# A change to a kernel

A Trainium2 kernel in raw Bass. Each change is traced through the code before it is run; then its result is given, and at the end why.

## The inputs

From the reference program:

~~~python
D_MODEL = 1024
BATCH = 1
SEQ = 256
DEPTH = 2
CHUNK = 64
N_MIXERS = 2
GLA_HEADS = 4
GLA_DK = D_MODEL // 2
GLA_DV = D_MODEL
GLA_DK_HEAD = GLA_DK // GLA_HEADS
GLA_DV_HEAD = GLA_DV // GLA_HEADS
GLA_GATE_RANK = 16
GLA_GATE_TAU = 16.0
GLA_IN_WIDTH = 2 * GLA_DK + 2 * GLA_DV + GLA_GATE_RANK
ATT_HEADS = 16
ATT_HEAD_DIM = D_MODEL // ATT_HEADS
LEFT_CHUNKS = 8
BAND = (LEFT_CHUNKS + 1) * CHUNK
MAX_REL = 128
N_REL = 2 * MAX_REL + 1
D_FF = 4 * D_MODEL
DEEPNORM_ALPHA = (2.0 * DEPTH) ** 0.25
DEEPNORM_BETA = (8.0 * DEPTH) ** -0.25
LN_EPS = 1e-5
RMS_EPS = 1e-6
NEG_INF = -1e30
N_GLA_LAYERS = (DEPTH + 1) // 2
N_ATT_LAYERS = DEPTH // 2
DEPTH_2 = 1
POOL_WIDTH = D_MODEL // 2
POOL_GROUPS = 4
POOL_GROUP_DIM = POOL_WIDTH // POOL_GROUPS
POOL_WINDOWS = (2, 4, 8, 16)
N_HEADS = 8
HEAD_DIM = 64
ATTN_WIDTH = N_HEADS * HEAD_DIM
ROT_DIM = HEAD_DIM // 4
ROPE_THETA = 500000.0
IDX_HEADS = 8
IDX_DIM = 64
TOPK_MAX = 256
Q_BLOCK = 128
N_BRANCH = 2
D_FF_2 = 2816
def setup_inputs(seed=0):
    out = dict(first_inputs(seed))
    for name, value in second_inputs(seed + 1).items():
        if name != "x":
            out[name + "_2"] = value
    return out
def setup_inputs(seed=0):
    import zlib
    import numpy as np
    out = dict(_drawn_inputs(seed))
    spreads = {}
    factors = {'gla_b_gk': 4.377,
     'gla_g_norm': 6.865,
     'att_b_in': 4.776,
     'att_rel_bias': 4.151,
     'conv_b_2': 4.264}
    for name, (base, spread) in spreads.items():
        noise = np.random.default_rng([zlib.crc32(name.encode()), seed]).standard_normal(out[name].shape)
        drawn = base * np.exp(spread * noise) if base else spread * noise
        out[name] = __import__('jax').numpy.asarray(drawn.astype(out[name].dtype))
    for name, factor in factors.items():
        out[name] = (out[name] * factor).astype(out[name].dtype)
    return out
~~~

## The kernel

This version passes the check below. Parts that the changes do not touch are left out, as marked.

~~~python
from contextlib import ExitStack
import numpy as np
import concourse.bass as bass
from concourse import mybir
F32 = mybir.dt.float32
F32R = mybir.dt.float32r
I32 = mybir.dt.int32
ACT = mybir.ActivationFunctionType
ALU = mybir.AluOpType
AX = mybir.AxisListType
P = 128
D = 1024
KT = D // P
S = 256
# ... lines 15 to 25 left out
TAKEN = -3e38
POOL_WINDOWS = (2, 4, 8, 16)
ATT2_H = 8
IDX_H = 8
# ... lines 30 to 35 left out
N_RAW, N_SPLIT, N_ADA_RING = 3, 3, 3
ADA_COLS = 6 * D
ADA_CHUNKS = KT * ADA_COLS // CW
HALF = 512
# ... lines 40 to 61 left out
USES += ["mv0", "mv1", "idx", "iq0", "iq1", "mq0", "mq1", "mk0", "mk1", "pu0", "pu1"]
USES += ["gate0", "gate1", "gate2", "gate3", "gate4", "pool0", "gate5", "pool1", "gate6", "gate7"]
USES += [f"cv{i}" for i in range(FT2)]
W = {name: i for i, name in enumerate(USES)}
# ... lines 66 to 68 left out
VEC_PARTS = [("c", KT), ("b_ada", DEPTH * 48), ("ln_g", 4 * KT), ("ln_b", 4 * KT), ("b_gk", 4),
             ("g_norm", 8), ("att_b", 24), ("pool_scale", 4), ("norm_mix", 8), ("norm_ffn", 8),
             ("conv_b", 2 * FT2), ("conv_w", 3 * 2 * FT2), ("norm_final", 8)]
VEC = {}
_at = 0
for _name, _n in VEC_PARTS:
    VEC[_name] = _at
# ... lines 76 to 82 stand in the diff
        self.sem, self.n = sem, 0
    def of(self, ins):
        ins.then_inc(self.sem, 1)
        self.n += 1
        return self.n
def build(nc, weights, ada, vecs, x_in, x_rows, ln_rows, final_row, w_gk2, rel_bias, pool_w, rope, pool_count, out):
    with ExitStack() as ctx:
# ... lines 90 to 99 left out
        weight_hi = [sb(f"weight_hi{i}", [P, CW], F32R) for i in range(N_SPLIT)]
        weight_lo = []
        for i in range(N_SPLIT):
# ... lines 103 to 112 left out
        act_hi = sb("act_hi", [P, KT, S], F32R)
        act_lo = sb("act_lo", [P, KT, S], F32R)
        vec = sb("vec", [P, N_VEC])
        mods.append(sb("mods1", [P, 48]))
        norm_scale = sb("norm_scale", [P, 2, KT])
# ... lines 118 to 146 left out
        ps = ctx.enter_context(nc.psum_tensor("ps", [P, 8, 512], F32))
        work = [ps[:, b, :] for b in range(2)]
        y_acc = ps[:, 2:6, :].rearrange("p a (b n) -> p (a b) n", b=2)
        def v_of(name, n=0):
            return vec[:, VEC[name] + n:VEC[name] + n + 1]
# ... lines 152 to 155 left out
        def bank(w):
            return work[w % 2]
# ... lines 158 to 161 left out
        def turned_tile(at, t, k):
            if at in BY_HALF:
                return ps[:, TURN_BANKS[at][2 * t + k // 4], k % 4 * P:(k % 4 + 1) * P]
            return ps[:, TURN_BANKS[at][k // 2], k % 2 * S + t * P:k % 2 * S + (t + 1) * P]
        def turned_pair(at, k):
            return ps[:, TURN_BANKS[at][k // 2], k % 2 * S:(k % 2 + 1) * S]
# ... lines 168 to 268 left out
        MLPS = ((D_FF // 256, 2, J_MLP0, "up0_", 0), (D_FF // 256, 2, J_MLP1, "up1_", 16), (FT2, 1, J_CONV, "cv", 32))
        def up_chunk(m, i):
            n = MLPS[m][0]
            return MLPS[m][2] + (2 * n - 4 if i == n - 1 else max(2 * i - 1, 0))
        def up_use(m, i):
            return W[f"{MLPS[m][3]}{i}"]
# ... lines 275 to 287 left out
        hi_full = [sem(f"hi_full{i}") for i in range(N_SPLIT)]
        lo_full = [sem(f"lo_full{i}") for i in range(N_SPLIT)]
        chunk_done = sem("chunk_done")
# ... lines 291 to 294 left out
        scale_in, hi_in, cast_in, lo_in, x_in_place = (sem(n) for n in ("scale_in", "hi_in", "cast_in", "lo_in", "x_in_place"))
        c_exp, c_done, c_summed, c_row_in, y_bank, normed, act_normed, shift_in, x_turned, v_done, ss_in, var_in, row_pow, full_in = (
            sem(n) for n in ("c_exp", "c_done", "c_summed", "c_row_in", "y_bank", "normed", "act_normed", "shift_in", "x_turned", "v_done", "ss_in", "var_in", "row_pow", "full_in"))
# ... lines 298 to 325 left out
        TAILS = ((J_OUT0 + 2, J_OUT0 + 3), (down_chunk(0, 14), down_chunk(0, 15)), (J_OUT1 + 2, J_OUT1 + 3),
                 (down_chunk(1, 14), down_chunk(1, 15)), (J_OUT2 + 2, J_OUT2 + 3),
                 (down_chunk(2, FT2 - 2), down_chunk(2, FT2 - 1)))
        ROOT_AT, SHIFT_AT = (0, 2, 4, 6, 10, 12), (0, 2, 4)
        def y_ready(at, t, n):
            if t == n == 1:
                return chunk_done, TAILS[at][1] + 1
# ... lines 333 to 338 stand in the diff
            return act_normed, 3 * at + (3 if t else n + 1)
        def sync_program(e):
            e.dma_start(vec[:, :], vecs).then_inc(vec_in, 16)
            e.dma_start(dev[:, :, :], x_in).then_inc(x_arrived, 16)
            e.dma_start(g_w2[:, :], w_gk2).then_inc(w2_in, 16)
            for j, size in enumerate(SIZES):
                if j < N_RAW:
                    e.wait_ge(ada_used, (1, 3, 5)[j])
                else:
                    e.wait_ge(lo_full[j % N_SPLIT], (j - N_RAW) // N_SPLIT + 1)
# ... lines 349 to 356 left out
        def tensor_program(e):
            def mm(o, a, b, start=False):
                return e.matmul(o, a, b, start=start, stop=False, skip_group_check=True)
            def products(j, outs, m_hi, m_lo, nk, wide, fresh, token_major):
                wh = weight_hi[j % N_SPLIT][:, 0:nk * wide].rearrange("p (k n) -> p k n", k=nk)
                wl = weight_lo[j % N_SPLIT][:, 0:nk * wide].rearrange("p (k n) -> p k n", k=nk)
                def at(n, k):
                    c = slice(n * P, (n + 1) * P)
                    start = fresh and k == 0 and outs[n][1] not in [b for _, b in outs[:n]]
                    if token_major:
                        a, al, b, bl = m_hi[:, k, c], m_lo[:, k, c], wh[:, k, :], wl[:, k, :]
                        return outs[n][0], (a, b), (al, b), (a, bl), start
                    a, al, b, bl = wh[:, k, c], wl[:, k, c], m_hi[:, k, :], m_lo[:, k, :]
                    return outs[n][0], (a, b), (a, bl), (al, b), start
                return at
            def chunk(j, outs, m_hi, m_lo, nk=KT, wide=256, ready=None):
                at = products(j, outs, m_hi, m_lo, nk, wide, True, False)
                e.wait_ge(hi_full[j % N_SPLIT], j // N_SPLIT + 1)
                for n in range(len(outs)):
                    for k in range(nk):
                        o, one, two, _, start = at(n, k)
                        if ready and n == 0:
                            e.wait_ge(*ready(k))
                        mm(o, *one, start=start)
                        mm(o, *two)
                e.wait_ge(lo_full[j % N_SPLIT], j // N_SPLIT + 1)
                for n in range(len(outs)):
                    for k in range(nk):
# ... lines 385 to 404 stand in the diff
                ts, c = slice(t * P, (t + 1) * P), slice(n * HALF, (n + 1) * HALF)
                for k in range(nk):
                    b = w[:, k, c]
                    if lo and j in MOVED and k == nk - 1 and n == 1:
                        b = weight_lo[j % N_SPLIT][:, nk * D - HALF + ASIDE:nk * D + ASIDE]
                    last = mm(y_of(at, t, n), m_hi[:, k0 + k, ts], b, start=fresh and not lo and k == 0)
                    if not lo:
                        mm(y_of(at, t, n), m_lo[:, k0 + k, ts], w[:, k, c])
                return last
            def row_half(j, at, t, m_hi, m_lo, k0, nk, fresh):
                e.wait_ge(hi_full[j % N_SPLIT], j // N_SPLIT + 1)
                for n in range(2):
                    rows_of(j, at, t, n, m_hi, m_lo, k0, nk, fresh, False)
                e.wait_ge(lo_full[j % N_SPLIT], j // N_SPLIT + 1)
# ... lines 419 to 421 left out
            def row_chunk(j, at, m_hi, m_lo, k0, nk, fresh):
                e.wait_ge(hi_full[j % N_SPLIT], j // N_SPLIT + 1)
# ... lines 424 to 426 left out
                e.wait_ge(lo_full[j % N_SPLIT], j // N_SPLIT + 1)
# ... lines 428 to 430 left out
                last.then_inc(chunk_done, 1)
            def tail(at, inputs, nk, between=None):
                (one, a_hi, a_lo, a0), (two, b_hi, b_lo, b0) = inputs
                j1, j2 = TAILS[at]
                e.wait_ge(*one)
# ... lines 436 to 438 left out
                e.wait_ge(*two)
                e.wait_ge(hi_full[j2 % N_SPLIT], j2 // N_SPLIT + 1)
                for n in range(2):
                    rows_of(j2, at, 0, n, b_hi, b_lo, b0, nk, False, False)
                    if n == 0:
                        e.wait_ge(lo_full[j2 % N_SPLIT], j2 // N_SPLIT + 1)
                    rows_of(j2, at, 0, n, b_hi, b_lo, b0, nk, False, True).then_inc(y_bank, 1)
                for n in range(2):
                    rows_of(j1, at, 1, n, a_hi, a_lo, a0, nk, False, False)
                    last = rows_of(j1, at, 1, n, a_hi, a_lo, a0, nk, False, True)
                    if n:
                        last.then_inc(chunk_done, 1)
                    rows_of(j2, at, 1, n, b_hi, b_lo, b0, nk, False, False)
                    rows_of(j2, at, 1, n, b_hi, b_lo, b0, nk, False, True).then_inc(chunk_done if n else y_bank, 1)
            def last_tail(inputs):
                (one, a_hi, a_lo), (two, b_hi, b_lo) = inputs
                j1, j2 = TAILS[5]
                e.wait_ge(*one)
# ... lines 457 to 459 left out
                e.wait_ge(*two)
                e.wait_ge(hi_full[j2 % N_SPLIT], j2 // N_SPLIT + 1)
                for n in range(2):
                    rows_of(j2, 5, 0, n, b_hi, b_lo, 0, 1, False, False)
                    if n == 0:
                        e.wait_ge(lo_full[j2 % N_SPLIT], j2 // N_SPLIT + 1)
                    rows_of(j2, 5, 0, n, b_hi, b_lo, 0, 1, False, True).then_inc(y_bank, 1)
                rows_of(j1, 5, 1, 1, a_hi, a_lo, 0, 1, False, False)
                rows_of(j1, 5, 1, 1, a_hi, a_lo, 0, 1, False, True).then_inc(chunk_done, 1)
                for n in range(2):
                    rows_of(j2, 5, 1, n, b_hi, b_lo, 0, 1, False, False)
                    rows_of(j2, 5, 1, n, b_hi, b_lo, 0, 1, False, True).then_inc(chunk_done if n else y_bank, 1)
            def turn(at, t):
                for n in range(2):
                    e.wait_ge(*rows_normed(at, t, n))
                    for k in range(4 * n, 4 * n + 4):
                        last = e.matmul(turned_tile(at, t, k), dev_rows[:, t, k * P:(k + 1) * P], ident[:, :],
                                        is_transpose=True, start=True, stop=True, skip_group_check=True)
                    last.then_inc(x_turned, 1)
            def v_half(j, t, w, ready=None, turn_at=None):
                ts = slice(t * P, (t + 1) * P)
                e.wait_ge(*emptied(w))
                for c in range(2):
                    wh, wl = (x[(j + c) % N_SPLIT][:, 0:CW].rearrange("p (k n) -> p k n", k=4) for x in (weight_hi, weight_lo))
                    if turn_at and turn_at[1] == 2 * c:
                        turn(turn_at[0], 1)
                    e.wait_ge(hi_full[(j + c) % N_SPLIT], (j + c) // N_SPLIT + 1)
                    for k in range(4):
                        if ready:
                            e.wait_ge(*ready(4 * c + k))
                        mm(bank(w), act_hi[:, 4 * c + k, ts], wh[:, k, :], start=(c == k == 0))
                        mm(bank(w), act_lo[:, 4 * c + k, ts], wh[:, k, :])
                    e.wait_ge(lo_full[(j + c) % N_SPLIT], (j + c) // N_SPLIT + 1)
                    for k in range(4):
                        last = mm(bank(w), act_hi[:, 4 * c + k, ts], wl[:, k, :])
                    if t:
                        last.then_inc(chunk_done, 1)
                if t == 0:
                    last.then_inc(v_done, 1)
            def keep_busy(use, n):
                e.wait_ge(*emptied(W[use]))
                for _ in range(n):
                    e.matmul(bank(W[use])[:, 0:P], ones_sq[:, :], ident[:, :], start=True, stop=True, skip_group_check=True)
            def mixer_values(j):
# ... lines 504 to 515 stand in the diff
                    for k in range(4):
                        last = mm(bank(W[f"mv{t}"]), act_hi[:, 4 * c + k, ts], ws[c][1][:, k, :])
                    return last
                e.wait_ge(*emptied(W["mv0"]))
# ... lines 520 to 531 stand in the diff
                return [(bank(w)[:, i * S:(i + 1) * S], w % 2) for i in range(n)]
            def y_tiles(first, n):
                return [(y_acc[:, first + i, :], 2 + (first + i) // 2) for i in range(n)]
            def project(j, w):
                e.wait_ge(*emptied(w))
                chunk(j, work_tiles(w), act_hi, act_lo)
            def first_mods(f):
# ... lines 539 to 543 left out
                for x in range(2):
                    c = slice(x * P, (x + 1) * P)
                    for k in range(U_ROWS, KT):
                        mm(ps[:, 6 + f % 2, c], raw[:, k, c], c_act[:, k:k + 1].broadcast_to([P, P]),
                           start=(x == 0 and k == U_ROWS))
                e.wait_ge(ada_used, f + 1)
                for x in range(2):
                    last = mm(ps[:, 6 + f % 2, x * P:(x + 1) * P], ada_acc[:, (2 * f + x) * P:(2 * f + x + 1) * P], ones_sq[:, :])
                last.then_inc(u_summed, 1)
            def first_chunk(j, outs, wide, tiles):
                at = products(j, outs, act_hi, act_lo, KT, wide, True, False)
                e.wait_ge(hi_full[j], 1)
                e.wait_ge(lo_full[j], 1)
                for k in tiles:
                    e.wait_ge(lo_in, LO_U + k + 1)
                    for n in range(len(outs)):
                        o, one, two, three, start = at(n, k)
# ... lines 561 to 579 left out
            for j, outs, wide, _ in first:
                first_chunk(j, outs, wide, (KT - 1,)).then_inc(chunk_done, 1)
# ... lines 582 to 634 left out
            def gla_turn(h):
                if h:
                    e.wait_ge(lo_in, LO_GLA + 2 * h)
# ... lines 638 to 646 left out
            def out0_half(i, t):
                e.wait_ge(lo_in, LO_GLA + 2 * i + 2)
# ... lines 649 to 675 left out
            out0_half(0, 1).then_inc(chunk_done, 1)
# ... lines 677 to 680 left out
            out0_half(1, 1).then_inc(chunk_done, 1)
            gla_turn(3)
            tail(0, [((lo_in, LO_GLA + 2 * h + 2), gla_hi, gla_lo, 2 * h) for h in (2, 3)], 2)
            e.wait_ge(lo_in, LO_GLA + KT)
            turn(0, 0)
            keep_busy("up0_0", 10)
            turn(0, 1)
            keep_busy("up0_0", 5)
            def up_down(m, at):
                n_blocks, tiles, _, _, h0 = MLPS[m]
                def down(i):
# ... lines 692 to 698 stand in the diff
                    project(up_chunk(m, i), up_use(m, i))
                project(up_chunk(m, n_blocks - 1), up_use(m, n_blocks - 1))
                down(n_blocks - 3)
                if m == 2:
                    last_tail([((hid_lo_in, h0 + i + 1), hid_hi[m][i % 2], hid_lo[m][i % 2])
                               for i in (n_blocks - 2, n_blocks - 1)])
                else:
                    tail(at + 1, [((hid_lo_in, h0 + i + 1), hid_hi[m][i % 2], hid_lo[m][i % 2], 0)
                                  for i in (n_blocks - 2, n_blocks - 1)], tiles)
            up_down(0, 0)
            keep_busy("av0", 5)
            turn(1, 0)
            keep_busy("av0", 4)
# ... lines 712 to 720 left out
            def att_turn(n, h, s_sb, ready):
# ... lines 722 to 724 left out
                e.wait_ge(*ready)
# ... lines 726 to 729 left out
            def values2(h):
                n, vs, pt_sb = ATT_H + h, m_v, m_pt
                e.wait_ge(*evacuated(W["mv1"]))
# ... lines 733 to 749 left out
            def values1(p):
# ... lines 751 to 753 left out
                if p >= 2:
                    e.wait_ge(lo_in, LO_ATT + p - 1)
# ... lines 756 to 896 left out
            for h in range(2):
# ... lines 898 to 901 left out
                chunk(J_MERGE + 2 * h, y_tiles(0, 4), m_mix_hi, m_mix_lo, nk=4, wide=512,
                      ready=(lambda k: (mix_lo_in, k + 1)) if h == 0 else None)
# ... lines 904 to 907 left out
                chunk(J_MERGE + 2 * h + 1, y_tiles(4, 4), m_o_hi, m_o_lo, nk=4, wide=512,
                      ready=(lambda k: (att_out, k + 1)) if h == 0 else None)
# ... lines 910 to 916 left out
            keep_busy("cv0", 8)
            turn(4, 1)
            keep_busy("cv0", 4)
            up_down(2, 4)
        def scalar_program(e):
            own = Steps(act_step)
            def split_hi(j):
                r, h, size = j % N_RAW, j % N_SPLIT, SIZES[j]
                e.wait_ge(raw_full[r], 16 * (j // N_RAW + 1))
                if j >= N_SPLIT:
                    e.wait_ge(chunk_done, j - N_SPLIT + 1)
                e.activation(weight_hi[h][:, 0:size], weight_raw[r][:, 0:size], ACT.Copy).then_inc(hi_full[h], 1)
            def evacuate(j, w, dst, src, scale=1.0):
                e.wait_ge(chunk_done, j + 1)
                e.activation(dst, src, ACT.Copy, scale=scale).then_inc(bank_free[w % 2], 1)
            def modulation(at, k):
                if at < 3:
                    return norm_scale[:, 0, k:k + 1], norm_scale[:, 1, k:k + 1], ACT.Identity
                return v_of("norm_mix" if at == 3 else "norm_ffn", k), 0.0, ACT.Copy
            def input_hi(at):
                for k in range(KT):
                    if k % 4 == 0:
                        e.wait_ge(x_turned, 4 * at + 3 + k // 4)
                    scale, bias, func = modulation(at, k)
                    if k % 4 < 2:
                        e.activation(act_hi[:, k, :], turned_pair(at, k), func, bias=bias, scale=scale).then_inc(hi_in, 1)
                        e.activation(square[:, k, :], turned_pair(at, k), func, bias=bias, scale=scale).then_inc(hi_in, 1)
# ... lines 944 to 949 stand in the diff
                for k in range(4):
                    src = turned_tile(at, t, k)
                    scale, bias, func = modulation(at, k)
                    e.activation(act_hi[:, k, ts], src, func, bias=bias, scale=scale).then_inc(hi_in, 1)
                    if t:
                        e.wait_ge(lo_in, LO_AT[at] + k + 1)
                    e.activation(full[:, k, :], src, func, bias=bias, scale=scale).then_inc(hi_in, 1)
                for k in range(4, KT):
                    e.wait_ge(full_in, FULL_AT[at] + 4 * t + k - 3)
                    e.activation(act_hi[:, k, ts], full[:, k, :], ACT.Copy).then_inc(hi_in, 1)
            def norm_rows(at, t, n):
                z = dev_rows[:, t, n * HALF:(n + 1) * HALF]
                e.wait_ge(shift_in, SHIFT_AT[at] + t + 1)
                e.activation(z, z, ACT.Identity, bias=row_root[:, t, 2:3],
                             scale=row_root[:, t, 1:2]).then_inc(act_normed, 1)
            def scale_rows(at, t, n):
                c = slice(n * HALF, (n + 1) * HALF)
                e.wait_ge(row_pow, ROOT_AT[at] + (2 + 2 * t if at == 3 else t + 1))
                e.activation(dev_rows[:, t, c], res[:, t, c], ACT.Copy, scale=row_root[:, t, 3:4]).then_inc(act_normed, 1)
            e.wait_ge(vec_in, 16)
            e.activation(c_act[:, :], vec[:, VEC["c"]:VEC["c"] + KT], ACT.Exp, scale=-1.0).then_inc(c_exp, 1)
# ... lines 971 to 973 left out
            for k in range(KT):
                scale, bias = norm_scale[:, 0, k:k + 1], mod(0, 0, k)
                e.wait_ge(u_mods, k + 1)
                e.activation(act_hi[:, k, :], dev[:, k, :], ACT.Identity, bias=bias, scale=scale).then_inc(hi_in, 1)
                e.activation(square[:, k, :], dev[:, k, :], ACT.Identity, bias=bias, scale=scale).then_inc(hi_in, 1)
# ... lines 979 to 983 left out
            e.wait_ge(chunk_done, 3)
            e.activation(g_q[:, 2:4, :], q1_ps, ACT.Copy, scale=GLA_DK ** -0.5).then_inc(q1_in, 1)
# ... lines 986 to 991 left out
            e.activation(g_e[:, :], g_e[:, :], ACT.Ln, bias=1.0).then_inc(log_gate, 1)
# ... lines 993 to 997 left out
            e.activation(g_e[:, :], g_la[:, :], ACT.Exp, scale=TAU).then_inc(e_pos, 1)
            e.activation(g_en[:, :], g_la[:, :], ACT.Exp, scale=-TAU).then_inc(e_neg, 1)
            e.wait_ge(end_in, 1)
            e.wait_ge(e_neg, 1)
            e.activation(g_la[:, :], g_qn[:, :, :].rearrange("p h t -> p (h t)"), ACT.Exp, scale=TAU).then_inc(e_end, 1)
# ... lines 1003 to 1018 left out
            def out_hi0(h):
                e.wait_ge(scored, GLA_H)
                e.wait_ge(g_turned, h + 1)
                for i in range(2):
                    e.activation(gla_hi[:, 2 * h + i, :], gla_turned_ps[:, i, :], ACT.Copy,
                                 scale=v_of("g_norm", 2 * h + i)).then_inc(cast_in, 1)
# ... lines 1025 to 1106 left out
            def qk(n):
                w = W[f"qk{n}"]
                j = J_ATT + 2 + n
                dst, first = (at_q, at_k)[n % 2], n // 2 * 2 + (n % 2) * KT
                e.wait_ge(chunk_done, j + 1)
                e.activation(dst[:, first % KT, :], halves(w)[:, 0, :], ACT.Identity, bias=v_of("att_b", first))
                e.activation(dst[:, first % KT + 1, :], halves(w)[:, 1, :], ACT.Identity,
                             bias=v_of("att_b", first + 1)).then_inc(bank_free[w % 2], 1)
# ... lines 1115 to 1133 left out
            def att_out_hi(n):
                e.wait_ge(o_turned, n + 1)
                e.activation(at_hi[:, n, :], ps[:, 6 + n % 2, S:2 * S], ACT.Identity,
                             bias=v_of("att_b", 16 + n)).then_inc(cast_in, 1)
# ... lines 1138 to 1165 left out
            input_hi(2)
            mlp(1)
            def row_squares(at, t, n):
                e.wait_ge(x_added, 4 * (at - 3) + 2 * t + n + 1)
                e.activation(junk[:, 2 * t + n, :], res[:, t, n * HALF:(n + 1) * HALF], ACT.Square,
                             scale=D ** -0.5, accum_out=square_sum[:, t, n:n + 1]).then_inc(ss_in, 1)
            split_hi(HELD[3])
            for n in range(2):
# ... lines 1174 to 1184 stand in the diff
            split_hi(J_MIX + 4)
            e.wait_ge(chunk_done, J_MIX + 3)
            e.activation(m_ik[:, :], bank(W["idx"])[:, 0:S], ACT.Copy).then_inc(ik_in, 1)
            e.activation(m_iw_rows[0:IDX_H, :], bank(W["idx"])[0:IDX_H, S:2 * S], ACT.Copy,
                         scale=IDX_H ** -0.5).then_inc(bank_free[W["idx"] % 2], 1)
            split_hi(J_MIX + 5)
            evacuate(J_MIX + 3, W["iq0"], m_iq[:, 0:2, :], halves(W["iq0"]))
# ... lines 1192 to 1197 left out
            def index_relu(h):
# ... lines 1199 to 1201 left out
                e.activation(relu_tmp[h % 2], ps[:, 2 + h % 4, 0:3 * P], ACT.Relu, scale=HD ** -0.5).then_inc(idx_relu, 1)
# ... lines 1203 to 1218 left out
            for h in range(ATT2_H):
# ... lines 1220 to 1223 left out
                if h in (4, 5):
                    e.wait_ge(pool_mm, h - 3)
                    e.wait_ge(roped, 21)
                    for g in (2 * (h - 4), 2 * (h - 4) + 1):
                        e.activation(m_mix_hi[:, g, :], bank(W[f"pool{h - 4}"])[:, g % 2 * S:(g % 2 + 1) * S], ACT.Copy,
                                     scale=v_of("pool_scale", g)).then_inc(mix_hi_in, 1)
# ... lines 1230 to 1240 left out
            for h in range(2):
                split_hi(J_MERGE + 2 * h + 2)
                split_hi(J_MERGE + 2 * h + 3)
                for i in range(2):
                    c = slice(4 * h + 2 * i, 4 * h + 2 * i + 2)
                    e.wait_ge(merge_sum, 2 * h + i + 1)
                    e.wait_ge(chunk_done, J_MERGE)
                    e.activation(act_hi[:, c, :], dev[:, c, :], ACT.Copy).then_inc(merge_cast, 1)
            for i in range(3):
                split_hi(J_OUT2 + 2 + i)
            for n in range(2):
                row_squares(4, 0, n)
            row_squares(4, 1, 0)
            for n in range(2):
# ... lines 1255 to 1261 stand in the diff
                e.wait_ge(chunk_done, up_chunk(2, i) + 1)
                if i >= 2:
                    e.wait_ge(hid_lo_in, 32 + i - 1)
                for x in range(2):
                    col = FT2 * x + i
                    e.activation(cv[p][:, x, :], halves(w)[:, x, :], ACT.Identity, bias=v_of("conv_b", col),
                                 scale=v_of("conv_w", 2 * 2 * FT2 + col)).then_inc(conv_in, 1)
                if mid is not None:
# ... lines 1270 to 1273 left out
                if i >= 2:
                    e.wait_ge(chunk_done, down_chunk(2, i - 2) + 1)
# ... lines 1276 to 1280 left out
            for i in range(2, FT2 - 1):
                split_hi(up_chunk(2, i) + 2)
                conv(i, up_chunk(2, i) + 3)
# ... lines 1284 to 1287 left out
            for t in range(ST):
# ... lines 1289 to 1291 left out
                e.activation(res[:, t, c], dev_rows[:, t, c], ACT.Copy, scale=row_root[:, t, 3:4]).then_inc(final_scaled, 1)
        def vector_program(e):
            own = Steps(dve_step)
            def split_lo(j, part=0, parts=1):
                r, h, n = j % N_RAW, j % N_SPLIT, SIZES[j] // parts
                a, b = part * n, (part + 1) * n
                e.wait_ge(hi_full[h], j // N_SPLIT + 1)
# ... lines 1299 to 1304 left out
                ins = e.tensor_tensor(weight_lo[h][:, a + at:b + at], weight_raw[r][:, c], weight_hi[h][:, c].bitcast(F32),
                                      ALU.subtract)
                if part == parts - 1:
                    ins.then_inc(lo_full[h], 1)
            ada_at = [0]
            def ada_chunk():
# ... lines 1311 to 1315 left out
                for x in range(2):
                    raw, col = ada_raw[slot][:, x * D:(x + 1) * D], KT * which + 2 * q + x
                    ins = e.scalar_tensor_tensor(out=raw, in0=raw, scalar=1.0, in1=c_row[:, :], op0=ALU.mult, op1=ALU.mult,
                                                 accum_out=mods[layer][:, col:col + 1])
                ins.then_inc(ada_used, 1)
            def add_bias(layer, which, kinds=1):
# ... lines 1322 to 1324 left out
                e.tensor_tensor(m, m, vec[:, b:b + w], ALU.add).then_inc(mods_in, 1)
            def gate_columns(at):
# ... lines 1327 to 1330 left out
                e.scalar_tensor_tensor(out=m, in0=m, scalar=1.0, in1=vec[:, b:b + KT], op0=ALU.add,
                                       op1=ALU.add).then_inc(gates_in, 1)
            def first_input():
                def mods_of_tile(f):
                    b = VEC["b_ada"] + f
                    e.wait_ge(u_summed, f + 1)
                    e.tensor_tensor(mod(0, 0, f), ps[:, 6 + f % 2, 0:1], vec[:, b:b + 1], ALU.add).then_inc(u_shift, 1)
                    e.wait_ge(u_shift, f + 1)
                    e.scalar_tensor_tensor(out=norm_scale[:, 0, f:f + 1], in0=ps[:, 6 + f % 2, P:P + 1], scalar=1.0,
                                           in1=vec[:, b + KT:b + KT + 1], op0=ALU.add, op1=ALU.add).then_inc(u_mods, 1)
                def residue(f):
                    e.wait_ge(hi_in, 2 * f + 2)
                    e.tensor_tensor(act_lo[:, f, :], square[:, f, :], act_hi[:, f, :].bitcast(F32),
                                    ALU.subtract).then_inc(lo_in, 1)
                e.wait_ge(c_done, 1)
                for f in range(KT):
# ... lines 1347 to 1353 left out
                    for k in range(1, U_ROWS):
                        e.wait_ge(dve_step, n)
                        ins = e.scalar_tensor_tensor(out=to, in0=raw[:, k, :], scalar=c_act[:, k:k + 1], in1=to,
                                                     op0=ALU.mult, op1=ALU.add)
                        if k < U_ROWS - 1:
                            n = own.of(ins)
                    ins.then_inc(ada_used, 1)
                    if f:
                        residue(f - 1)
                    if f in (2, 5, 7):
                        split_lo((2, 5, 7).index(f))
# ... lines 1365 to 1375 stand in the diff
                        e.wait_ge(hi_in, HI_AT[at] + k // 4 * 6 + 2 * (k % 4) + 2)
                    else:
                        e.wait_ge(hi_in, HI_AT[at] + k // 4 * 6 + k % 4 + 3)
                        e.wait_ge(full_in, FULL_AT[at] + k // 4 * 2 + k % 4 - 1)
                    e.tensor_tensor(act_lo[:, k, :], square[:, k, :], act_hi[:, k, :].bitcast(F32),
                                    ALU.subtract).then_inc(lo_in, 1)
                if at < 3:
                    e.wait_ge(scale_in, at + 1)
                for a in (0, 4):
                    if a and between:
                        between()
                    e.wait_ge(x_turned, 4 * at + 3 + a // 4)
                    for k in (a + 2, a + 3):
                        full_value(at, k, square[:, k, :], turned_pair(at, k))
                    for k in range(a, a + 4):
                        residue(k)
            def input_lo_half(at, t, between=None):
                ts = slice(t * P, (t + 1) * P)
                if t == 0 and at < 3:
                    e.wait_ge(scale_in, at + 1)
                def residue(k):
                    e.wait_ge(hi_in, HI_AT[at] + 12 * t + (2 * k + 2 if k < 4 else k + 5))
                    if k >= 4:
                        e.wait_ge(full_in, FULL_AT[at] + 4 * t + k - 3)
                    e.tensor_tensor(act_lo[:, k, ts], full[:, k, :], act_hi[:, k, ts].bitcast(F32),
                                    ALU.subtract).then_inc(lo_in, 1)
                for k in range(4):
                    residue(k)
                    if k == 0:
                        e.wait_ge(x_turned, 4 * at + 2 * t + 2)
                    if t:
                        e.wait_ge(hi_in, HI_AT[at] + k + 9)
                        e.wait_ge(lo_in, LO_AT[at] + k + 5)
                    full_value(at, k + 4, full[:, k + 4, :], turned_tile(at, t, k + 4))
                if between:
                    between()
                for k in range(4, KT):
                    residue(k)
            def ln_scales(idx, layer, sc, sh, ready):
                g0, b0 = VEC["ln_g"] + KT * idx, VEC["ln_b"] + KT * idx
                lg, lb = vec[:, g0:g0 + KT], vec[:, b0:b0 + KT]
                e.wait_ge(*ready)
# ... lines 1418 to 1422 left out
                e.tensor_tensor(norm_scale[:, 1, :], norm_scale[:, 1, :], mod(layer, sh), ALU.add).then_inc(scale_in, 1)
            def ln_part(at, t, n, between=None):
# ... lines 1425 to 1428 left out
                ins = e.tensor_tensor(z, y_of(at, t, n), gate_row(at)[:, n * HALF:(n + 1) * HALF], ALU.mult)
                if at in (0, 2) and t == 0:
                    w = W[("o", "", "y")[at] + str(n)]
                    ins.then_inc(bank_free[w % 2], 1)
                    e.wait_ge(*evacuated(w))
                else:
                    e.wait_ge(dve_step, own.of(ins))
# ... lines 1436 to 1711 left out
            def out_residue1(n):
                e.wait_ge(cast_in, KT + n + 1)
                e.scalar_tensor_tensor(out=at_lo[:, n, :], in0=ps[:, 6 + n % 2, S:2 * S], scalar=v_of("att_b", 16 + n),
                                       in1=at_hi[:, n, :].bitcast(F32), op0=ALU.add, op1=ALU.subtract).then_inc(lo_in, 1)
            def att_softmax(n, h, s_sb, st_sb, b0, b1, b_ready):
# ... lines 1717 to 1722 left out
                for a, cols, b in ((0, slice(0, P), b0), (1, slice(P, 3 * P), b1)):
                    e.scalar_tensor_tensor(out=s[:, cols], in0=sp[:, cols], scalar=HD ** -0.5, in1=b, op0=ALU.mult,
                                           op1=ALU.add).then_inc(biased, 1)
# ... lines 1726 to 1760 left out
                split_lo(J_OUT1 + i)
            ln_first(2)
            ln_second(2)
            input_lo(2)
            split_lo(HELD[2])
            mlp(1)
            ln_variance(0, [ln_part(3, 0, n) for n in range(2)])
# ... lines 1768 to 1778 stand in the diff
                a, b = rope_tmp[0][:, 0:m, :], rope_tmp[1][:, 0:m, :]
                cb, sb_ = (v.unsqueeze(1).broadcast_to([P, m, S]) for v in (cos_t, sin_t))
                e.wait_ge(*at)
                e.wait_ge(tables_in[0], 16)
                if n:
                    e.wait_ge(roped, 3 * n)
                e.tensor_tensor(a, x, cb, ALU.mult).then_inc(roped, 1)
# ... lines 1786 to 1788 left out
                e.tensor_tensor(x, a, b, ALU.add).then_inc(roped, 1)
            def index_sum(h):
                e.wait_ge(idx_relu, h + 1)
                e.wait_ge(iw_in, 1)
                for a, cols in ((0, slice(0, P)), (1, slice(P, 3 * P))):
                    rel, w = relu_tmp[h % 2][:, cols], m_iw[:, a, h:h + 1]
                    if h == 0:
                        ins = e.tensor_scalar(m_score[:, cols], rel, w, None, ALU.mult)
                    else:
                        e.wait_ge(idx_sum, 2 * (h - 1) + a + 1)
                        ins = e.scalar_tensor_tensor(out=m_score[:, cols], in0=rel, scalar=w, in1=m_score[:, cols],
                                                     op0=ALU.mult, op1=ALU.add)
                    ins.then_inc(idx_sum, 1)
            top_at = [0]
            def top(n):
                for i in range(top_at[0], top_at[0] + n):
# ... lines 1805 to 1809 left out
                    if i // 2 % 2 == 0:
                        ins = e.max(m_top[:, a, :], m_score[:, cols])
                    else:
                        ins = e.match_replace(m_score[:, cols], m_top[:, a, :], m_score[:, cols], TAKEN)
                    ins.then_inc(top_step, 1)
# ... lines 1815 to 1838 left out
            def pool_means(g):
# ... lines 1840 to 1855 left out
                e.scalar_tensor_tensor(out=u[:, 16:S], in0=a[:, 16:S], scalar=1.0 / POOL_WINDOWS[g], in1=u[:, 16:S],
                                       op0=ALU.mult, op1=ALU.subtract).then_inc(pooled, 1)
                e.wait_ge(dve_step, n)
                e.wait_ge(pooled, g + 1)
            def pool_residue(half):
                for i in range(2):
# ... lines 1862 to 1866 left out
                    ins = e.tensor_scalar(pool_scaled, bank(W[f"pool{half}"])[:, i * S:(i + 1) * S], v_of("pool_scale", g), None,
                                          ALU.mult)
                    if i:
                        ins.then_inc(bank_free[W[f"pool{half}"] % 2], 1)
# ... lines 1871 to 1874 left out
                    e.tensor_tensor(m_mix_lo[:, g, :], pool_scaled, m_mix_hi[:, g, :].bitcast(F32),
                                    ALU.subtract).then_inc(mix_lo_in, 1)
            def out_lo(n):
                e.wait_ge(o_hi_in, n + 1)
                e.tensor_tensor(m_o_lo[:, n, :], ps[:, 6 + n % 2, 0:S], m_o_hi[:, n, :].bitcast(F32),
                                ALU.subtract).then_inc(att_out, 1)
# ... lines 1881 to 1895 left out
            for h in range(2):
                c = slice(4 * h, 4 * h + 4)
                e.wait_ge(chunk_done, J_MERGE + 2 * h + 1)
# ... lines 1899 to 1902 left out
                e.wait_ge(chunk_done, J_MERGE + 2 * h + 2)
# ... lines 1904 to 1907 left out
                for i, c in enumerate(cs):
                    e.wait_ge(att_gated, 2 * h + i + 1)
                    e.tensor_tensor(dev[:, c, :], dev[:, c, :], square[:, c, :], ALU.add).then_inc(merge_sum, 1)
                for i, c in enumerate(cs):
                    e.wait_ge(merge_cast, 2 * h + i + 1)
                    e.wait_ge(merge_sum, 2 * h + i + 1)
                    e.tensor_tensor(act_lo[:, c, :], dev[:, c, :], act_hi[:, c, :].bitcast(F32),
                                    ALU.subtract).then_inc(merged, 1)
                split_lo(J_MERGE + 2 * h + 3)
            for i in range(3):
                split_lo(J_OUT2 + 2 + i)
            for n in range(2):
                add_part(4, 0, n)
            add_part(4, 1, 0)
            square_root(4, 0)
# ... lines 1923 to 1929 stand in the diff
                b = halves(w)
                def tap(n, x):
                    return v_of("conv_w", 2 * FT2 * n + FT2 * x + i)
                if half_lo is not None:
                    split_lo(half_lo, 0, 2)
                e.wait_ge(conv_in, 2 * i + 2)
                steps = [own.of(e.scalar_tensor_tensor(
                    out=cv[p][:, x, 1:S], in0=b[:, x, 0:S - 1], scalar=tap(1, x), in1=cv[p][:, x, 1:S], op0=ALU.mult,
                    op1=ALU.add)) for x in range(2)]
                e.wait_ge(dve_step, steps[0])
                e.scalar_tensor_tensor(out=cv[p][:, 0, 2:S], in0=b[:, 0, 0:S - 2], scalar=tap(0, 0),
                                       in1=cv[p][:, 0, 2:S], op0=ALU.mult, op1=ALU.add).then_inc(conv_tap, 1)
                e.wait_ge(dve_step, steps[1])
                e.scalar_tensor_tensor(out=cv[p][:, 1, 2:S], in0=b[:, 1, 0:S - 2], scalar=tap(0, 1),
                                       in1=cv[p][:, 1, 2:S], op0=ALU.mult, op1=ALU.add).then_inc(bank_free[w % 2], 1)
                if half_lo is not None:
                    split_lo(half_lo, 1, 2)
                if wait_lo is not None:
# ... lines 1948 to 1953 left out
                if wait_lo is not None:
                    split_lo(wait_lo, 1, 2)
                e.wait_ge(hid_hi_in, 32 + i + 1)
                e.tensor_tensor(hid_lo[2][p][:, 0, :], cv[p][:, 0, :], hid_hi[2][p][:, 0, :].bitcast(F32),
                                ALU.subtract).then_inc(hid_lo_in, 1)
# ... lines 1959 to 2130 left out
        def _(e):
            sync_program(e)
        @block.tensor
        def _(e):
            tensor_program(e)
        @block.scalar
        def _(e):
            scalar_program(e)
        @block.vector
        def _(e):
            vector_program(e)
        @block.gpsimd
        def _(e):
# ... lines 2144 to 2261 left out
~~~

## The check

Each version is built for the chip and then run in the instruction-level simulator with its race detector on. The run must end, and the outputs must be finite and agree with the reference within bounds. A version can fail by a data race, a semaphore race, a deadlock, NaN or inf, wrong values, a read of memory that it has not written, or a refusal by the build. The simulator fills memory that was never written with NaN and refuses most reads of bytes that still belong to an earlier tile.

## Change 1, to the kernel above

~~~diff
--- before.py
+++ after.py
@@ -76,7 +76,8 @@
     _at += _n
 N_VEC = _at
 LO_U, LO_GLA, LO_LN0, LO_LN1, LO_ATT, LO_LN2, LO_MIX, LO_FFN = 0, 8, 16, 24, 40, 48, 56, 72
-LO_AT, HI_AT, FULL_AT = (LO_LN0, LO_LN1, LO_LN2, LO_MIX, LO_FFN), (16, 28, 52, 64, 88), (0, 4, 12, 16, 24)
+LO_AT, HI_AT, FULL_AT = (LO_LN0, LO_LN1, LO_LN2, LO_MIX, LO_FFN), (16, 28, 52, 64, 80), (0, 4, 12)
+MIX_FIRST = 6
 HELD = (J_MLP0 + 1, J_ATT + 1, J_MLP1 + 1, J_MIX + 1, J_CONV + 1)
 class Steps:
     def __init__(self, sem):
@@ -333,6 +334,10 @@
             return y_bank, 3 * at + 2 * t + n + 1
         def x_ready(at, t=0):
             return lambda k: (lo_in, LO_AT[at] + KT * t + k + 1)
+        def hi_ready(at, t=0):
+            if at >= 3:
+                return lambda k: (hi_in, HI_AT[at] + KT * t + k + 1)
+            return lambda k: (hi_in, HI_AT[at] + k // 4 * 6 + (2 * (k % 4) + 1 if k % 4 < 2 else k % 4 + 3))
         def rows_normed(at, t, n):
             if t == 1 and n == 0:
                 return normed, at + 1
@@ -385,20 +390,22 @@
                         o, _, _, three, _ = at(n, k)
                         last = mm(o, *three)
                 last.then_inc(chunk_done, 1)
-            def chunk_by_k(j, w, ready):
+            def chunk_by_k(j, w, hi, lo):
                 e.wait_ge(*emptied(w))
                 at = products(j, work_tiles(w), act_hi, act_lo, KT, 256, True, False)
                 e.wait_ge(hi_full[j % N_SPLIT], j // N_SPLIT + 1)
+                e.wait_ge(lo_full[j % N_SPLIT], j // N_SPLIT + 1)
                 for k in range(KT):
-                    e.wait_ge(*ready(k))
+                    e.wait_ge(*hi(k))
                     for n in range(2):
-                        o, one, two, _, start = at(n, k)
+                        o, one, _, three, start = at(n, k)
                         mm(o, *one, start=start)
-                        mm(o, *two)
-                e.wait_ge(lo_full[j % N_SPLIT], j // N_SPLIT + 1)
-                for n in range(2):
-                    for k in range(KT):
-                        last = mm(at(n, k)[0], *at(n, k)[3])
+                        mm(o, *three)
+                for k in range(KT):
+                    e.wait_ge(*lo(k))
+                    for n in range(2):
+                        o, _, two, _, _ = at(n, k)
+                        last = mm(o, *two)
                 last.then_inc(chunk_done, 1)
             def rows_of(j, at, t, n, m_hi, m_lo, k0, nk, fresh, lo):
                 w = (weight_lo if lo else weight_hi)[j % N_SPLIT][:, 0:nk * D].rearrange("p (k n) -> p k n", k=nk)
@@ -504,12 +511,17 @@
                 ws = [[x[(j + c) % N_SPLIT][:, 0:CW].rearrange("p (k n) -> p k n", k=4) for x in (weight_hi, weight_lo)]
                       for c in range(2)]
                 def high(t, c):
-                    ts, ready = slice(t * P, (t + 1) * P), x_ready(3, t)
+                    ts = slice(t * P, (t + 1) * P)
                     e.wait_ge(hi_full[(j + c) % N_SPLIT], (j + c) // N_SPLIT + 1)
                     for k in range(4):
-                        e.wait_ge(*ready(4 * c + k))
+                        e.wait_ge(*hi_ready(3, t)(4 * c + k))
                         mm(bank(W[f"mv{t}"]), act_hi[:, 4 * c + k, ts], ws[c][0][:, k, :], start=(c == k == 0))
-                        mm(bank(W[f"mv{t}"]), act_lo[:, 4 * c + k, ts], ws[c][0][:, k, :])
+                def residues(t, tiles):
+                    ts = slice(t * P, (t + 1) * P)
+                    for k in tiles:
+                        e.wait_ge(*x_ready(3, t)(k))
+                        last = mm(bank(W[f"mv{t}"]), act_lo[:, k, ts], ws[k // 4][0][:, k % 4, :])
+                    return last
                 def low(t, c):
                     ts = slice(t * P, (t + 1) * P)
                     e.wait_ge(lo_full[(j + c) % N_SPLIT], (j + c) // N_SPLIT + 1)
@@ -520,12 +532,15 @@
                 high(0, 0)
                 low(0, 0)
                 high(0, 1)
-                keep_busy("mv1", 6)
+                residues(0, range(MIX_FIRST))
                 turn(3, 1)
-                keep_busy("mv1", 3)
+                residues(0, range(MIX_FIRST, KT))
+                keep_busy("mv1", 2)
                 high(1, 0)
-                low(1, 0).then_inc(chunk_done, 1)
+                low(1, 0)
                 high(1, 1)
+                residues(1, range(4)).then_inc(chunk_done, 1)
+                residues(1, range(4, KT))
                 low(0, 1).then_inc(v_done, 1)
                 low(1, 1).then_inc(chunk_done, 1)
             def work_tiles(w, n=2):
@@ -692,7 +707,7 @@
                     p = i % 2
                     e.wait_ge(hid_lo_in, h0 + i + 1)
                     row_chunk(down_chunk(m, i), at + 1, hid_hi[m][p], hid_lo[m][p], 0, tiles, i == 0)
-                chunk_by_k(up_chunk(m, 0), up_use(m, 0), x_ready(at))
+                chunk_by_k(up_chunk(m, 0), up_use(m, 0), hi_ready(at), x_ready(at))
                 project(up_chunk(m, 1), up_use(m, 1))
                 for i in range(2, n_blocks - 1):
                     down(i - 2)
@@ -944,6 +959,16 @@
                     else:
                         e.wait_ge(full_in, FULL_AT[at] + k // 4 * 2 + k % 4 - 1)
                         e.activation(act_hi[:, k, :], square[:, k, :], ACT.Copy).then_inc(hi_in, 1)
+            def root_mean_hi(at, t=None):
+                for k in range(KT):
+                    if t is None and k % 4 == 0:
+                        e.wait_ge(x_turned, 4 * at + 3 + k // 4)
+                    elif t is not None and k % 4 == 0:
+                        e.wait_ge(x_turned, 4 * at + 2 * t + 1 + k // 4)
+                    scale, bias, func = modulation(at, k)
+                    src = turned_pair(at, k) if t is None else turned_tile(at, t, k)
+                    dst = act_hi[:, k, :] if t is None else act_hi[:, k, t * P:(t + 1) * P]
+                    e.activation(dst, src, func, bias=bias, scale=scale).then_inc(hi_in, 1)
             def input_hi_half(at, t):
                 ts = slice(t * P, (t + 1) * P)
                 e.wait_ge(x_turned, 4 * at + 2 * t + 1)
@@ -1174,11 +1199,11 @@
                 row_squares(3, 0, n)
             for n in range(2):
                 scale_rows(3, 0, n)
-            input_hi_half(3, 0)
+            root_mean_hi(3, 0)
             for n in range(2):
                 row_squares(3, 1, n)
             scale_rows(3, 1, 1)
-            input_hi_half(3, 1)
+            root_mean_hi(3, 1)
             for t in range(ST):
                 split_hi(J_MIX + 2 + t)
                 v_out(J_MIX, W[f"mv{t}"], m_v[:, t, :], t)
@@ -1255,7 +1280,7 @@
                 scale_rows(4, 0, n)
             row_squares(4, 1, 1)
             scale_rows(4, 1, 1)
-            input_hi(4)
+            root_mean_hi(4)
             split_hi(HELD[4])
             def conv(i, mid=None):
                 w, p = W[f"cv{i}"], i % 2
@@ -1365,11 +1390,15 @@
                 mods_of_tile(KT - 1)
                 residue(KT - 1)
             def full_value(at, k, dst, src):
-                if at < 3:
-                    ins = e.tensor_scalar(dst, src, norm_scale[:, 0, k:k + 1], norm_scale[:, 1, k:k + 1], ALU.mult, ALU.add)
-                else:
-                    ins = e.tensor_scalar(dst, src, v_of("norm_mix" if at == 3 else "norm_ffn", k), None, ALU.mult)
-                ins.then_inc(full_in, 1)
+                e.tensor_scalar(dst, src, norm_scale[:, 0, k:k + 1], norm_scale[:, 1, k:k + 1], ALU.mult,
+                                ALU.add).then_inc(full_in, 1)
+            def root_mean_lo(at, tiles, t=None):
+                for k in tiles:
+                    e.wait_ge(*hi_ready(at, t or 0)(k))
+                    c = slice(0, S) if t is None else slice(t * P, (t + 1) * P)
+                    src = turned_pair(at, k) if t is None else turned_tile(at, t, k)
+                    e.scalar_tensor_tensor(out=act_lo[:, k, c], in0=src, scalar=v_of("norm_mix" if at == 3 else "norm_ffn", k),
+                                           in1=act_hi[:, k, c].bitcast(F32), op0=ALU.mult, op1=ALU.subtract).then_inc(lo_in, 1)
             def input_lo(at, between=None):
                 def residue(k):
                     if k % 4 < 2:
@@ -1768,11 +1797,13 @@
             last_rows(0, last_scaled(0))
             step = ln_part(3, 1, 0, lambda: square_root(3, 0))
             ln_variance(1, [step, ln_part(3, 1, 1)])
-            input_lo_half(3, 0)
             last_rows(1, last_scaled(1))
+            root_mean_lo(3, range(3), 0)
             square_root(3, 1)
+            root_mean_lo(3, range(3, MIX_FIRST), 0)
             rms_second(3)
-            input_lo_half(3, 1)
+            root_mean_lo(3, range(MIX_FIRST, KT), 0)
+            root_mean_lo(3, range(KT), 1)
             split_lo(HELD[3])
             def rope(n, x, at):
                 m = x.shape[1]
@@ -1923,7 +1954,7 @@
             add_part(4, 1, 1)
             square_root(4, 1)
             rms_second(4)
-            input_lo(4)
+            root_mean_lo(4, range(KT))
             split_lo(HELD[4])
             def conv(i, half_lo=None, whole_lo=None, wait_lo=None):
                 w, p = W[f"cv{i}"], i % 2
~~~

### Trace

1. The diff, hunk by hunk.
- Constants: `HI_AT[4]` 88 to 80, `FULL_AT` cut to three entries, `MIX_FIRST = 6`.
- `hi_ready`: new wait values on `hi_in`.
- `chunk_by_k`: hi products first behind `hi(k)`, `act_lo` products last behind `lo(k)`; `lo_full` wait moved up.
- `mixer_values`: `high` waits on `hi_in`; new `residues`; `turn(3, 1)` now follows `residues(0, range(6))`; the first `chunk_done` moves.
- `up_down`: passes `hi_ready(at)` and `x_ready(at)`.
- ScalarE: `root_mean_hi` replaces `input_hi_half(3, t)` and `input_hi(4)`; it reads turned PSUM banks and writes `act_hi`.
- VectorE: `full_value` loses a branch; `root_mean_lo` reads the same turned PSUM banks, writes `act_lo`, and replaces `input_lo_half(3, t)` and `input_lo(4)`.

2. Do the `hi_in` counts agree? `root_mean_hi(3, 0)` gives 65 to 72 and `root_mean_hi(3, 1)` gives 73 to 80, so `HI_AT[4] = 80` holds and `root_mean_hi(4)` gives 81 to 88. `hi_ready(3, 1)(7)` is 64 + 8 + 8 = 80 and `hi_ready(4)(7)` is 88. For `at < 3`, `input_hi` increments per group of four: hi0 1, square0 2, hi1 3, square1 4, hi2 5, hi3 6. The formula returns 1, 3, 5, 6 and then 7, 9, 11, 12. Each wait names the matching `act_hi` write.

3. Does `lo_in` keep its count? At 3, VectorE increments for t = 0, k = 0 to 7, then t = 1: 57 to 72, ending at `LO_FFN = 72`. `x_ready(3, 1)(7)` is 56 + 8 + 8 = 72. At 4 the values run 73 to 80. `FULL_AT[at]` is now indexed only with 0, 1 and 2 in the printed calls. The counts are unchanged.

4. Do the values change? In `chunk_by_k`, `at` returns (wh, m_hi), (wh, m_lo), (wl, m_hi), so `three` needs only `act_hi` and `weight_lo`, and `two` runs behind `lo(k)`. `start` stays on n = 0, k = 0; n = 1 finds its bits clear and overwrites. All three products remain. `root_mean_lo` forms src × scale − hi, the residue as before. Its operands are one PSUM tensor input, one SBUF tensor input and an SBUF pointer scalar, all from partition 0, which is legal for VectorE.

5. Is there a cycle from the earlier `lo_full` wait? The first up chunk is `up_chunk(m, 0) = J + 0`, while the held chunk is `HELD = J + 1`. Where `split_lo(J + 0)` is issued lies partly in lines left out. The held split follows `root_mean_lo`, which waits only on `hi_in`, and that chain needs only `x_turned`.

6. Is there a cycle round `turn(3, 1)`? TensorE waits for `lo_in` 62 before it. VectorE reaches 62 in `root_mean_lo(3, range(3, 6), 0)`, ahead of `rms_second(3)`. Between lies `square_root(3, 1)`, which needs `row_squares(3, 1, n)`; ScalarE issues those after `root_mean_hi(3, 0)`, which needs only `x_turned` 13 and 14 from `turn(3, 0)`. `normed` for the turn comes later from VectorE without waiting on TensorE in the printed lines. No cycle forms.

7. Is a weight slot released early? The first `chunk_done` sits on `residues(1, range(4))`, the last reader of `ws[0][0]` since k // 4 = 0; `low(1, 0)` precedes it. The Trainium skill, "TensorE: Matmul & The Clock Gate", states that matmuls start and end in program order, so slot c = 0 is free at that increment. `low(1, 1)` follows `residues(1, range(4, 8))` and covers slot c = 1.

8. Which waits left with the removed blocks? `input_lo` had `e.wait_ge(x_turned, 4 * at + 3 + a // 4)`; `root_mean_lo` reaches the transposes through `hi_in`, because ScalarE waited on `x_turned` first. `keep_busy("mv1", 2)` still brings `emptied(W["mv1"])` before `high(1, 0)`. The old `input_lo(4)` read the bank of k = 2, 3 while ScalarE read the bank of k = 0, 1, and its residues read SBUF only. That split kept the two engines in different banks, and it is gone.

9. Do ScalarE and VectorE now meet in one bank at 4? `turned_pair(4, k)` is `ps[:, TURN_BANKS[4][k // 2], k % 2 * S:(k % 2 + 1) * S]`, so k = 0 and k = 1 share one bank on all 128 partitions, columns 0 to 255 and 256 to 511. ScalarE reads k = 0, raises `hi_in` to 81, and issues k = 1 with no wait, since 1 % 4 is not 0. VectorE waits for `hi_in >= 81` only and then reads `turned_pair(4, 0)`. Its read and ScalarE's read of k = 1 fall in the same bank with nothing between them. The pairs (2, 3), (4, 5) and (6, 7) repeat this at 83, 85 and 87. The Trainium skill, "PSUM — Partial Sum Buffer", states that two engines on one bank and quadrant collide, read against read and at disjoint columns included.

10. The same question at 3, which runs earlier. If 3 is in `BY_HALF` (set in lines left out), the tile is `ps[:, TURN_BANKS[3][2 * t + k // 4], k % 4 * P:...]`, four k per bank; otherwise k // 2 picks the bank. In both forms k = 0 and k = 1 share a bank. For t = 0, `root_mean_lo(3, range(3), 0)` waits `hi_in >= 65` while ScalarE goes on to k = 1. `last_rows(1, ...)` and `ln_variance` before it are left out, so whether they order VectorE after all of `root_mean_hi(3, 0)` is unseen. For t = 1 the printed lines decide: the preceding `root_mean_lo(3, range(6, 8), 0)` waits up to 72, then k = 0 waits `hi_in >= 73` and reads the bank. ScalarE's read of k = 1 is the instruction that raises 74, and it carries no wait on `lo_in`. The removed `input_hi_half` had `e.wait_ge(lo_in, LO_AT[at] + k + 1)`, and the old VectorE reads went to the k + 4 bank. The two reads are unordered, and both engines start on the same increment.

11. Remaining places. `turn(3, 1)` writes banks while VectorE still reads k = 6, 7 of t = 0; with `BY_HALF` these are entries 2, 3 against entry 1, and `TURN_BANKS` is left out. `act_hi` overwrites follow `x_turned`, which comes after earlier matmul readers in program order. No buffer is added.

12. Weighing. Counts, values, slots and wait cycles close in steps 2 to 7. The fault that stands is the unordered pair of PSUM reads: VectorE's `root_mean_lo` on tile k against ScalarE's `root_mean_hi` on tile k + 1 of the same bank. It is lacking an order on every schedule at 3 with t = 1 and again at 4, and possibly already at t = 0. The forecast is a data race in the form of a PSUM bank conflict, first met in the mixer input at 3; the main doubt is whether the detector counts read against read.

Verdict before the run: it fails with a data race (chance of passing: 30 in 100).

### Result

The version failed with a data race.

~~~text
PsumBankConflict: PSUM bank conflict (core 0): DVE READ(ps) and the earlier Activation READ(ps) both use PSUM bank 6, partitions 0-31, and nothing orders them: the earlier instruction is Activation instruction #336 and engine DVE is only synchronized with Activation instructions through #333.
Prior Instruction I-8682 : ACT Activation out=[dt.float32r@act_hi_set+768:[[2048, 128], [1, 128]]] in=[dt.float32@ps_set+3456:[[4096, 128], [1, 128]], 0, dt.float32@vec_set+211:[[408, 128], [1, 1]], 0] func=ActivationFunctionType.Copy  update:S[hi_in]++1
Current Instruction I-10748 : DVE TensorScalarPtr wait:S[hi_in]>=65 out=[dt.float32r@act_lo_set:[[2048, 128], [1, 128]]] in=[dt.float32@ps_set+3072:[[4096, 128], [1, 128]], dt.float32@vec_set+208:[[408, 128], [1, 1]], dt.float32@act_hi_set:[[2048, 128], [1, 128]]] op0=AluOpType.mult reverse0=False op1=AluOpType.subtract reverse1=False apply_transpose=False is_tensor_scalar_addr=False is_scalar_tensor_tensor=True is_tensor_tensor_scan=False negate_second_output=False  update:S[lo_in]++1
~~~

## Trying a fix

Step 10's fault, at t = 0: DVE, behind `hi_in` 65 (Activation #333), reads k = 0 at ps+3072; Activation #336 reads k = 3 at ps+3456, bank 6. `root_mean_lo` must wait for the bank's last ScalarE read, in pairs at 4 also (step 9).

~~~diff
--- before.py
+++ after.py
@@ -1395,5 +1395,5 @@
             def root_mean_lo(at, tiles, t=None):
                 for k in tiles:
-                    e.wait_ge(*hi_ready(at, t or 0)(k))
+                    e.wait_ge(*hi_ready(at, t or 0)(k | (1 if t is None else 3)))
                     c = slice(0, S) if t is None else slice(t * P, (t + 1) * P)
                     src = turned_pair(at, k) if t is None else turned_tile(at, t, k)
~~~

The waits become 68, 72, 76 and 80 at 3, and 82, 84, 86 and 88 at 4, so ScalarE has left each bank before VectorE enters it. `root_mean_hi` waits only for `x_turned`, and `turn(3, 1)` follows `lo_in` 62, which needs `hi_in` 72 from t = 0 alone, so no cycle forms. No count changes. The remaining risk is the left-out `TURN_BANKS`: if t = 1 reused the banks of t = 0, another conflict would show; distinct banks are likely. Chance of passing: 85 in 100.

The patched version passed the check.

The run confirms that no reported conflict is left at 3 or 4; the patched version was not run on a chip. The patch cures the fault and gives up only VectorE's start after the first tile of a bank. "`root_mean_lo` must wait" is too strict: giving the engines different banks, as before the change, would also do. The forecast's "distinct banks are likely" is a guess at the left-out `TURN_BANKS`. The 3 and 4 parts were not tested apart.

## Why change 1 failed

The deciding rule comes from the Trainium skill, "PSUM — Partial Sum Buffer": two engines may not use one bank and quadrant at once, reads and disjoint columns included. Before the change VectorE took tiles of the other bank (k + 4 by halves, k = 2, 3 against 0, 1 in pairs), and the residues read SBUF.

A chip is exposed too: by that page, such reads, where they overlap in time, raise `PSUM_COLLISION` and mostly return wrong data (not run on a chip).

The trace in hindsight. Step 10 decided it at 3 for t = 1, and step 9 holds for the same fault at 4. The last clause of step 10 is inexact: VectorE's read of k = 0 starts on `hi_in >= 73`, but ScalarE's read of k = 1 waits on no increment and simply follows k = 0 in its queue; the reads are unordered all the same. Step 10 left t = 0 open on left-out lines; the message settles it, since the conflict arises there. The partner named is k = 3 rather than k + 1, which shows the four-per-bank form. The detector does count read against read, the doubt of step 12. The repeats at t = 1 and at 4 were not reported; the patched version closes both. Steps 5, 6 and 11 rested on left-out lines; the patched version keeps that code and passes in the simulator.

To carry over. When a change makes two engines use PSUM in a pipeline, map each tile index to its bank. Any two accesses by different engines to one bank and quadrant, reads included, need an order in one direction or the other, or the engines must be in different banks or quadrants. A wait for the matching tile does not order the later tiles of its bank.
